# TensorE expert section: the four-turn register loop unrolled into straight-line code, with the large-count sections built after it

A Trainium2 kernel in raw Bass, reviewed for correctness before it was run.

## The reference

~~~python
import math
import jax, jax.numpy as jnp
from jax import lax
import numpy as np
D_MODEL = 2048
BATCH = 1
SEQ = 256
DEPTH = 1
N_ATT_HEADS = 8
HEAD_DIM = 128
ATT_WIDTH = N_ATT_HEADS * HEAD_DIM
DILATED_PATTERNS = ((128, 1), (512, 4), (2048, 16))
ATT_BLOCK = 128
N_SGU_GROUPS = 8
SGU_WIDTH = 1024
SGU_GROUP_DIM = SGU_WIDTH // N_SGU_GROUPS
SGU_CHUNK = 128
N_BRANCHES = 2
BRANCH_WIDTH = 1024
IN_COLS = 3 * ATT_WIDTH + 2 * SGU_WIDTH + N_BRANCHES * D_MODEL
N_REL_BUCKETS = 32
REL_MAX_DISTANCE = 2048
N_EXPERTS = 16
N_EXPERT_GROUPS = 4
EXPERTS_PER_GROUP = N_EXPERTS // N_EXPERT_GROUPS
TOP_K = 2
D_EXPERT = 1024
DEEPNORM_ALPHA = (2 * DEPTH) ** 0.25
DEEPNORM_BETA = (8 * DEPTH) ** -0.25
LN_EPS = 1e-5
N_MOD = 6
kernel_name = "hybrid_dilated_sgu_grouped_moe_deepnorm"
def layer_norm(x, g, b):
    xf = x.astype(jnp.float32)
    mu = xf.mean(-1, keepdims=True)
    var = jnp.mean(jnp.square(xf - mu), -1, keepdims=True)
    return ((xf - mu) * lax.rsqrt(var + LN_EPS)).astype(x.dtype) * g + b
def t5_causal_bucket(dist):
    max_exact = N_REL_BUCKETS // 2
    d_f = jnp.maximum(dist, 1).astype(jnp.float32)
    large = max_exact + (jnp.log(d_f / max_exact) / math.log(REL_MAX_DISTANCE / max_exact)
                         * (N_REL_BUCKETS - max_exact)).astype(jnp.int32)
    large = jnp.minimum(large, N_REL_BUCKETS - 1)
    return jnp.where(dist < max_exact, dist, large)
def dilated_window_attention(q, k, v, rel_bias, window, dilation):
    B, S, H, E = q.shape
    L = S // dilation
    span = window // dilation
    nb = -(-L // ATT_BLOCK)
    Lp = nb * ATT_BLOCK
    def to_classes(t):
        t = t.reshape(B, L, dilation, H, E).transpose(0, 2, 1, 3, 4)
        return jnp.pad(t, ((0, 0), (0, 0), (0, Lp - L), (0, 0), (0, 0)))
    qc, kc, vc = to_classes(q), to_classes(k), to_classes(v)
    qb = qc.reshape(B, dilation, nb, ATT_BLOCK, H, E)
    def windows(t):
        tp = jnp.pad(t, ((0, 0), (0, 0), (ATT_BLOCK, 0), (0, 0), (0, 0)))
        tp = tp.reshape(B, dilation, nb + 1, ATT_BLOCK, H, E)
        return jnp.concatenate([tp[:, :, :-1], tp[:, :, 1:]], axis=3)
    kw, vw = windows(kc), windows(vc)
    q_loc = jnp.arange(ATT_BLOCK)[:, None]
    k_loc = jnp.arange(2 * ATT_BLOCK)[None, :]
    delta = q_loc + ATT_BLOCK - k_loc
    band = (delta >= 0) & (delta <= span)
    bucket = t5_causal_bucket(jnp.maximum(delta, 0) * dilation)
    bias = jnp.transpose(rel_bias[bucket], (2, 0, 1)).astype(jnp.float32)
    k_abs = (jnp.arange(nb)[:, None] - 1) * ATT_BLOCK + k_loc
    mask = band[None] & (k_abs >= 0)[:, None, :]
    s = jnp.einsum('brnqhe,brnkhe->brnhqk', qb, kw).astype(jnp.float32) * (E ** -0.5) + bias
    s = jnp.where(mask[:, None], s, -jnp.inf)
    m = s.max(-1, keepdims=True)
    p = jnp.exp(s - m)
    denom = p.sum(-1, keepdims=True)
    o = jnp.einsum('brnhqk,brnkhe->brnqhe', (p / denom).astype(v.dtype), vw)
    lse = (m + jnp.log(denom))[..., 0]
    o = o.reshape(B, dilation, Lp, H, E)[:, :, :L].transpose(0, 2, 1, 3, 4).reshape(B, S, H, E)
    lse = lse.transpose(0, 1, 2, 4, 3).reshape(B, dilation, Lp, H)[:, :, :L]
    lse = lse.transpose(0, 2, 1, 3).reshape(B, S, H)
    return o, lse
def dilated_mixture(q, k, v, rel_bias):
    outs, lses = [], []
    for window, dilation in DILATED_PATTERNS:
        o, lse = dilated_window_attention(q, k, v, rel_bias, window, dilation)
        outs.append(o)
        lses.append(lse)
    wts = jax.nn.softmax(jnp.stack(lses, 0), axis=0)
    o = jnp.einsum('pbsh,pbshe->bshe', wts, jnp.stack(outs, 0).astype(jnp.float32))
    return o.astype(q.dtype)
def spatial_gating(z, ln_g, ln_b, w_s, b_s):
    B, S, _ = z.shape
    z = jax.nn.gelu(z)
    u, v = jnp.split(z, 2, axis=-1)
    nc = S // SGU_CHUNK
    v = v.reshape(B, nc, SGU_CHUNK, N_SGU_GROUPS, SGU_GROUP_DIM)
    v = layer_norm(v, ln_g.reshape(N_SGU_GROUPS, SGU_GROUP_DIM), ln_b.reshape(N_SGU_GROUPS, SGU_GROUP_DIM))
    causal = jnp.tril(jnp.ones((SGU_CHUNK, SGU_CHUNK), dtype=bool))
    w = jnp.where(causal[None], w_s, 0).astype(v.dtype)
    mixed = jnp.einsum('gts,bnsge->bntge', w, v) + b_s.T[:, :, None]
    return u * mixed.reshape(B, S, SGU_WIDTH)
def grouped_moe(h, router_w, router_b, w_gate, w_up, w_down):
    B, S, D = h.shape
    t = h.reshape(-1, D)
    logits = (t @ router_w).astype(jnp.float32) + router_b
    aff = jax.nn.softmax(logits, axis=-1)
    aff_g = aff.reshape(-1, N_EXPERT_GROUPS, EXPERTS_PER_GROUP)
    group_score = lax.top_k(aff_g, TOP_K)[0].sum(-1)
    best_group = jnp.argmax(group_score, axis=-1)
    in_group = jax.nn.one_hot(best_group, N_EXPERT_GROUPS, dtype=jnp.bool_)[:, :, None]
    masked = jnp.where(in_group, aff_g, -1.0).reshape(-1, N_EXPERTS)
    top_val, top_idx = lax.top_k(masked, TOP_K)
    top_w = top_val / top_val.sum(-1, keepdims=True)
    combine = jnp.sum(jax.nn.one_hot(top_idx, N_EXPERTS, dtype=jnp.float32) * top_w[..., None], axis=1)
    combine = combine.astype(t.dtype)
    y = jnp.zeros_like(t)
    for e in range(N_EXPERTS):
        hid = jax.nn.silu(t @ w_gate[e]) * (t @ w_up[e])
        y = y + combine[:, e:e + 1] * (hid @ w_down[e])
    return y.reshape(B, S, D)
def setup_inputs(seed: int = 0) -> dict:
    key = jax.random.key(seed)
    ks = jax.random.split(key, 24)
    nrm = lambda k, shape, s: jax.random.normal(k, shape, jnp.float32) * s
    D, L = D_MODEL, DEPTH
    return {
        'x': nrm(ks[0], (BATCH, SEQ, D), 1.0),
        'c': nrm(ks[1], (BATCH, D), 1.0),
        'rel_bias': nrm(ks[2], (N_REL_BUCKETS, N_ATT_HEADS), 0.5),
        'router_w': nrm(ks[3], (D, N_EXPERTS), D ** -0.5),
        'router_b': nrm(ks[4], (N_EXPERTS,), 0.01),
        'ada_w': nrm(ks[5], (L, D, N_MOD * D), D ** -0.5),
        'ada_b': nrm(ks[6], (L, N_MOD * D), 0.02),
        'w_in': nrm(ks[7], (L, D, IN_COLS), D ** -0.5),
        'sgu_ln_g': 1.0 + nrm(ks[8], (L, SGU_WIDTH), 0.02),
        'sgu_ln_b': nrm(ks[9], (L, SGU_WIDTH), 0.02),
        'sgu_w': nrm(ks[10], (L, N_SGU_GROUPS, SGU_CHUNK, SGU_CHUNK), SGU_CHUNK ** -0.5),
        'sgu_b': 1.0 + nrm(ks[11], (L, N_SGU_GROUPS, SGU_CHUNK), 0.02),
        'w_branch': nrm(ks[12], (L, N_BRANCHES, BRANCH_WIDTH, D), BRANCH_WIDTH ** -0.5),
        'w_out': nrm(ks[13], (L, D, D), DEEPNORM_BETA * D ** -0.5),
        'ln1_g': 1.0 + nrm(ks[14], (L, D), 0.02),
        'ln1_b': nrm(ks[15], (L, D), 0.02),
        'ln2_g': 1.0 + nrm(ks[16], (L, D), 0.02),
        'ln2_b': nrm(ks[17], (L, D), 0.02),
        'exp_w_gate': nrm(ks[18], (L, N_EXPERTS, D, D_EXPERT), D ** -0.5),
        'exp_w_up': nrm(ks[19], (L, N_EXPERTS, D, D_EXPERT), D ** -0.5),
        'exp_w_down': nrm(ks[20], (L, N_EXPERTS, D_EXPERT, D), DEEPNORM_BETA * D_EXPERT ** -0.5),
    }
def reference(x, c, rel_bias, router_w, router_b, ada_w, ada_b, w_in, sgu_ln_g, sgu_ln_b,
              sgu_w, sgu_b, w_branch, w_out, ln1_g, ln1_b, ln2_g, ln2_b,
              exp_w_gate, exp_w_up, exp_w_down):
    B, S, D = x.shape
    cond = jax.nn.silu(c)
    for l in range(DEPTH):
        mod = cond @ ada_w[l] + ada_b[l]
        sh1, sc1, g1, sh2, sc2, g2 = jnp.split(mod[:, None, :], N_MOD, axis=-1)
        xm = x * (1 + sc1) + sh1
        proj = xm @ w_in[l]
        q, k, v, z, gate_logits = jnp.split(
            proj, [ATT_WIDTH, 2 * ATT_WIDTH, 3 * ATT_WIDTH, 3 * ATT_WIDTH + 2 * SGU_WIDTH], axis=-1)
        hs = (B, S, N_ATT_HEADS, HEAD_DIM)
        y_att = dilated_mixture(q.reshape(hs), k.reshape(hs), v.reshape(hs), rel_bias)
        y_att = y_att.reshape(B, S, ATT_WIDTH)
        y_sgu = spatial_gating(z, sgu_ln_g[l], sgu_ln_b[l], sgu_w[l], sgu_b[l])
        branches = jnp.einsum('bspw,pwd->bspd', jnp.stack([y_att, y_sgu], axis=2), w_branch[l])
        gates = jax.nn.sigmoid(gate_logits.reshape(B, S, N_BRANCHES, D))
        mix = jnp.sum(gates * branches, axis=2) @ w_out[l]
        x = layer_norm(DEEPNORM_ALPHA * x + g1 * mix, ln1_g[l], ln1_b[l])
        hm = x * (1 + sc2) + sh2
        f = grouped_moe(hm, router_w, router_b, exp_w_gate[l], exp_w_up[l], exp_w_down[l])
        x = layer_norm(DEEPNORM_ALPHA * x + g2 * f, ln2_g[l], ln2_b[l])
    return x
_drawn_inputs = setup_inputs
def setup_inputs(seed=0):
    import zlib
    import numpy as np
    out = dict(_drawn_inputs(seed))
    spreads = {}
    factors = {'router_b': 8.0,
     'sgu_ln_g': 3.626,
     'sgu_ln_b': 8.0,
     'sgu_b': 3.578,
     'ln2_g': 2.903,
     'ln2_b': 2.827}
    for name, (base, spread) in spreads.items():
        noise = np.random.default_rng([zlib.crc32(name.encode()), seed]).standard_normal(out[name].shape)
        drawn = base * np.exp(spread * noise) if base else spread * noise
        out[name] = __import__('jax').numpy.asarray(drawn.astype(out[name].dtype))
    for name, factor in factors.items():
        out[name] = (out[name] * factor).astype(out[name].dtype)
    return out
~~~

## The kernel before

This version passed the check below.

Parts that the change does not touch are left out, as marked.

~~~python
from contextlib import ExitStack
import concourse.bass as bass
from concourse import mybir
F32 = mybir.dt.float32
I32 = mybir.dt.int32
ALU = mybir.AluOpType
ACT = mybir.ActivationFunctionType
AX_X = mybir.AxisListType.X
P = 128
D = 2048
T = 256
TT = T // P
KC = D // P
H = 8
G = 8
MOD = 6
NE = 16
NG = 4
F = 1024
PATTERNS = ((128, 1), (512, 4), (2048, 16))
BUCKETS = 32
ALPHA = 2.0 ** 0.25
EPS = 1e-5
QSCALE = float(P) ** -0.5
UW = 512
RING = 3
SLOT = KC * UW
CAP = 64
EXTRA = {1: (64, 32, 2), 2: (96, 32, 3), 3: (128, 64, 4), 4: (192, 64, 7)}
GRP = 4
TOE = 384
FAR = 1024.0
W_UNITS = ([("v", 0), ("v", 1), ("z", 0), ("q", 0), ("q", 1), ("k", 0), ("k", 1), ("u", 0), ("u", 1), ("z", 1)]
           + [(kind, j) for j in range(4) for kind in ("gate0", "gate1", "branch")]
           + [("out", j) for j in range(4)])
IN_COL = {"q": 0, "k": 1024, "v": 2048, "u": 3072, "z": 4096, "gate0": 5120, "gate1": 7168}
SH1, SC1, G1, SH2, SC2, G2 = range(MOD)
ADA_UNITS = [(m, j) for j in range(4) for m in (SC1, SH1)] + [(m, j) for m in (G1, SC2, SH2, G2) for j in range(4)]
ADA_FIRST = 8
ADA_EARLY_DVE = (3, 5, 7)
# ... lines 41 to 46 left out
BY_ROWS = 3
STREAM = []
# ... lines 49 to 54 left out
AT = {u: n for n, u in enumerate(STREAM)}
NFRONT = len(STREAM)
ODD_ROWS = (AT["rows", 1], AT["rows", 3])
def fills(n):
    return n // RING - sum(m <= n and m % RING == n % RING for m in ODD_ROWS)
NW = len(W_UNITS)
E_UNITS = 6
JOBS = [(i, m) for i, (kind, _) in enumerate(W_UNITS) for m in range(4 if kind == "branch" else 2)]
JOB = {im: n for n, im in enumerate(JOBS)}
# ... lines 64 to 69 left out
SCHEDULE = []
ADA_ROWS = {(1, 0): range(0, 6), (1, 1): range(6, 12), (0, 0): range(12, KC)}
_att = 0
for _i, (_kind, _j) in list(enumerate(W_UNITS))[BY_ROWS:]:
# ... lines 74 to 86 left out
    if _i == 11:
        SCHEDULE += [("mix", m) for m in range(4)]
def expert_at(g, le):
    return le % GRP * GRP + g + le // GRP
def strips(x):
# ... lines 92 to 104 left out
SUM_BANKS = (6, 7, 2, 3)
GATHER_JOBS = KC // 2 // len(SUM_BANKS)
HALF_NO = {sh: n for n, sh in enumerate(((0, 0), (0, 1), (1, 0), (2, 0), (2, 1), (3, 0), (4, 0), (5, 0)))}
HALVES = len(HALF_NO)
E_PLACES = 7
LOOP_SLOT = 104
TURN_HALVES = 2 * GRP * E_UNITS
def place_of(t, h):
    return (2 * t + h) % TURN_HALVES % E_PLACES
LAST_USE = [max(range(i, TURN_HALVES, E_PLACES)) for i in range(E_PLACES)]
def uses(i):
    return len(range(i, TURN_HALVES, E_PLACES))
BANK_JOBS = GATHER_JOBS + 2 * GRP
def program(nc, x_tok_d, x_T_d, c_T_d, rel_bias_d, router_w_d, router_b_d, ada_w_d, ada_b_d, ada_bT_d, w_in_d,
            sgu_g_d, sgu_b_d, sgu_wT_d, sgu_bias_d, w_branch_d, w_out_d, ln1_g_d, ln1_b_d, ln2_g_d, ln2_b_d,
            w_up_gate_d, w_down_d, square_d, slots_d, buckets_d, out_d):
    with ExitStack() as ctx:
        def sb(name, cols, dt=F32, parts=P):
            return ctx.enter_context(nc.sbuf_tensor(name, [parts, cols], dt))
        def sem(name):
            return ctx.enter_context(nc.semaphore(name))
# ... lines 126 to 153 left out
        psum = [ctx.enter_context(nc.psum_tensor(f"bank{i}", [P, 512], F32)) for i in range(8)]
# ... lines 155 to 226 left out
        toe_dram = nc.dram_tensor("toe_dram", (H, P, TOE), F32, kind="Internal")
        loaded = [[sem(f"ring{i}_half{h}_loaded") for h in range(2)] for i in range(RING)]
        slot_freed = sem("slot_seen_free_by_sp")
        extra_end = {mybir.EngineType.PE: sem("extra_section_end_pe"),
                     mybir.EngineType.Activation: sem("extra_section_end_act"),
                     mybir.EngineType.DVE: sem("extra_section_end_dve")}
        extras_added = sem("extra_tiles_added")
        last_place = sem("last_place_loaded")
# ... lines 235 to 305 left out
        routed = sem("routed")
        hot_ready = sem("hot_ready")
        hotw_ready = sem("hotw_ready")
        t_full = sem("turned_full")
        t_taken = sem("turned_taken")
        m_full = [sem(f"bank{b}_full") for b in SUM_BANKS]
        m_taken = [sem(f"bank{b}_taken") for b in SUM_BANKS]
        h_full = sem("h_full")
        h_silu = sem("h_silu")
        hid_ready = sem("hid_ready")
        y_full = sem("y_full")
        y_ready = sem("y_ready")
        x_pe = [None] + [sem(f"extra{x}_pe") for x in EXTRA]
        x_act = [None] + [sem(f"extra{x}_act") for x in EXTRA]
        x_dve = [None] + [sem(f"extra{x}_dve") for x in EXTRA]
        out_ready = sem("out_ready")
        block = ctx.enter_context(nc.Block())
# ... lines 323 to 357 left out
        def _(sp):
# ... lines 359 to 375 left out
            def load_bias():
                sp.wait_ge(s_toed, 16)
                blocks = bass.AP(toe_dram[:, :, :].tensor, P - 1, [[TOE - 1, P], [P * TOE, H], [1, T]])
                sp.dma_start(toep, blocks).then_inc(s_toe, 16)
            def load_gating():
# ... lines 381 to 418 left out
            load_unit_half(RING + 1, 1)
            for n, (kind, i) in list(enumerate(STREAM))[RING + 2:]:
                if kind != "rows":
                    unit_used(sp, n - RING)
                if kind == "rows":
                    for part, (dst, kind, width) in enumerate(zip(row_parts(n), ("v", "z"), (2, 1))):
                        if i >= 2:
                            sp.wait_ge(rows_used, 2 * (i - 2) + part + 1)
# ... lines 427 to 437 left out
            def load_half(g, t, h):
                e, s = expert_at(g, t // E_UNITS), t % E_UNITS
                part = slice(h * SLOT // 2, (h + 1) * SLOT // 2)
                src = w_up_gate_d[bass.ds(e, 1), s, :, part] if s < 4 else w_down_d[bass.ds(e, 1), s - 4, :, part]
                sp.dma_start(expert_half(t, h), src.rearrange("o p n -> p (o n)")).then_inc(expert_landed(t, h), 16)
            def half_multiplied(g, t, h):
# ... lines 444 to 456 left out
            load_half(0, RING, 0)
            with sp.Fori(0, NE // GRP - 1) as g:
                for i in range(E_PLACES, TURN_HALVES):
                    half_multiplied(g, (i - E_PLACES) // 2, (i - E_PLACES) % 2)
                    load_half(g, i // 2, i % 2)
                for i in (E_PLACES - 1, *range(E_PLACES - 1)):
                    half_multiplied(g, LAST_USE[i] // 2, LAST_USE[i] % 2)
                    load_half(g, GRP * E_UNITS + i // 2, i % 2)
            for i in range(E_PLACES, TURN_HALVES):
                half_multiplied(NE // GRP - 1, (i - E_PLACES) // 2, (i - E_PLACES) % 2)
                load_half(NE // GRP - 1, i // 2, i % 2)
            half_multiplied(NE // GRP - 1, LAST_USE[E_PLACES - 1] // 2, LAST_USE[E_PLACES - 1] % 2)
            sp.dma_start(ln2g, ln2_g_d.to_broadcast([P, D])).then_inc(s_ln2, 16)
            sp.dma_start(ln2b, ln2_b_d.to_broadcast([P, D])).then_inc(s_ln2, 16)
            for a in range(TT):
                for q in range(4):
                    cols = slice(q * 512, (q + 1) * 512)
                    sp.wait_ge(out_ready, 4 * a + q + 1)
                    sp.dma_start(out_d[a * P:(a + 1) * P, cols], acc[:, a, cols]).then_inc(s_out, 16)
            sp.wait_ge(s_out, 16 * 4 * TT)
        @block.gpsimd
        def _(pool):
            pool.memset(eps[:, :], EPS).then_inc(s_ones, 1)
            pool.memset(ones[:, :], 1.0).then_inc(s_ones, 1)
            pool.memset(cond_pad[:, :], 0.0).then_inc(s_pad, 1)
            pool.memset(ada_bias[:, :], 0.0).then_inc(s_biaspad, 1)
            pool.wait_ge(s_sguw, 16)
            w3 = sgu_wT[:, :].rearrange("p (g t) -> p g t", g=G)
            pool.affine_select(out=w3, in_=w3, compare_op=ALU.is_ge, fill=0.0, base=0,
                               pattern=[[0, G], [1, P]], channel_multiplier=-1).then_inc(causal, 1)
        def sum_bank(x, a, c):
            spare = psum[4] if x == 4 else psum[EXTRA[x][2]]
            four = (psum[6], psum[7], psum[4] if strips(x) == 4 else psum[5], spare)
            if strips(x) == 4:
                if a is None:
                    return four[c][:, :].rearrange("p (a n) -> p a n", a=TT)
                return four[c][:, a * 256:(a + 1) * 256]
            return four[2 * a + c][:, :]
        def few_tokens(eng, name, count, body, announced=None):
            here = nc.cur_bb
            jump = eng.br_cond(count > EXTRA[1][0], on_true=f"{name}_more", on_false=f"{name}_few")
            if announced is not None:
                jump.branch_hint(announced)
            nc.switch_bb(f"{name}_few", parent=here)
            body(())
            eng.br(f"{name}_end")
            nc.switch_bb(f"{name}_end", parent=here)
            return here
        announcing = (mybir.EngineType.PE,)
        def leave(eng, label, announced):
            jump = eng.br(label)
            if announced is not None:
                jump.branch_hint(announced)
        def more_tokens(eng, name, kind, count, here, body):
            more = nc.body(f"{name}_more", parent=here, valid_engines=[kind])
            with more:
                above = nc.cur_bb
                eng.br_cond(count > EXTRA[2][0], on_true=f"{name}_over_two", on_false=f"{name}_one_extra")
                nc.switch_bb(f"{name}_one_extra", parent=above)
                announced = eng.mark_branch_hint_location() if kind in announcing else None
                body((1,))
                eng.sem_inc(extra_end[kind], 1)
                leave(eng, f"{name}_end", announced)
                nc.switch_bb(f"{name}_over_two", parent=above)
                above = nc.cur_bb
                eng.br_cond(count > EXTRA[3][0], on_true=f"{name}_all_extra", on_false=f"{name}_two_extra")
                nc.switch_bb(f"{name}_two_extra", parent=above)
                announced = eng.mark_branch_hint_location() if kind in announcing else None
                body((1, 2))
                eng.sem_inc(extra_end[kind], 1)
                leave(eng, f"{name}_end", announced)
                nc.switch_bb(f"{name}_all_extra", parent=above)
                announced = eng.mark_branch_hint_location() if kind in announcing else None
                body((1, 2, 3, 4))
                eng.sem_inc(extra_end[kind], 1)
                leave(eng, f"{name}_end", announced)
        def bank_of(x, n):
            return psum[n] if x == 0 else psum[EXTRA[x][2]]
        def expert_pe(pe, mm, g, le, xs):
            ne = g * GRP + le
            def tokens(x, k):
                return xe[:, k, le * CAP:(le + 1) * CAP] if x == 0 else xx[x][:, k, :]
            def gate_up(x, j, half, ks=range(8)):
                parts = [expert_half(le * E_UNITS + 2 * j + half, h).rearrange("p (k u n) -> p k u n", k=4, u=2)
                         for h in range(2)]
                n, m = P // strips(x), 512 // strips(x)
                for k in ks:
                    w = parts[k // 4]
                    for c in range(strips(x)):
                        last = nc.tensor.matmul(bank_of(x, j)[n * c:n * c + n, 0:2 * m], tokens(x, 8 * half + k),
                                                w[:, k % 4, :, m * c:m * c + m],
                                                start=(half == 0 and k == 0), stop=(half == 1 and k == 7),
                                                tile_position=(0, n * c), skip_group_check=True)
                return last
            def down(x, q, ks):
# ... lines 552 to 568 left out
            def add_up(of, q):
# ... lines 570 to 572 left out
                for a in range(TT):
                    for c in range(2):
                        b = 2 * a + c
                        pe.wait_ge(m_taken[b], g * BANK_JOBS + GATHER_JOBS + 2 * of + q + 1)
                        scatter(psum[SUM_BANKS[b]][:, :], back0[of % 2], 0, ysb[q], c, a).then_inc(m_full[b], 1)
            def turn_weights():
                pe.wait_ge(hotw_ready, ne + 1)
# ... lines 580 to 582 left out
            def extra(sec):
                def run(x):
                    xp, xa, xd = x_pe[x], x_act[x], x_dve[x]
                    R, C = rounds(x), strips(x)
# ... lines 587 to 594 left out
                    def gather(q):
                        for a in range(TT):
                            for c in range(C):
                                col = c * (D // C) + q * 512
                                last = nc.tensor.matmul(own[n * c:n * c + n, :], hotx[:, a, 0:n],
                                                        x1[:, a, col:col + 512], start=(a == 0), stop=(a == TT - 1),
                                                        tile_position=(0, n * c), skip_group_check=True)
                        last.then_inc(xp, 1)
# ... lines 603 to 659 left out
            if le == 0:
                for b in range(len(SUM_BANKS)):
                    pe.wait_ge(m_taken[b], g * BANK_JOBS + GATHER_JOBS + 1)
            if xs:
                if le > 0:
                    add_up(le - 1, 0)
                    add_up(le - 1, 1)
                    for b in range(len(SUM_BANKS)):
                        pe.wait_ge(m_taken[b], g * BANK_JOBS + GATHER_JOBS + 2 * le + 1)
                turn_weights()
            first, last = range(4), range(4, 8)
# ... lines 671 to 675 left out
            loaded_half(0, 0)
            if len(xs) == 1:
                extra("gather")(1)
                pe.wait_ge(y_ready, ne * 2 + 1)
# ... lines 680 to 682 left out
                extra("A")(1)
            elif len(xs) == 2:
                extra("gather")(1)
                pe.wait_ge(y_ready, ne * 2 + 1)
# ... lines 687 to 730 left out
            loaded_half(4, 0)
            if len(xs) > 2:
                for x in xs:
                    extra("turn E")(x)
                    extra("E")(x)
                    extra("add E")(x)
            pe.wait_ge(t_taken, ne * 3 + 3)
            if len(xs) == 1:
                extra("turn E")(1)
                down(0, 0, range(2))
                extra("E")(1)
                down(0, 0, range(2, 3))
            elif len(xs) == 2:
                extra("turn E")(1)
                down(0, 0, range(1))
# ... lines 746 to 754 left out
            down(0, 0, range(3, 4)).then_inc(half_used, 1)
            if 0 < len(xs) < 3:
                extra("add E")(1)
            pe.wait_ge(t_taken, ne * 3 + 4)
            loaded_half(4, 1)
            down(0, 0, last).then_inc(y_full, 1)
            if len(xs) == 2:
                extra("add E")(2)
            loaded_half(5, 0)
            for x in xs:
                extra("F")(x)
                if len(xs) > 2:
                    extra("add F")(x)
            down(0, 1, first).then_inc(half_used, 1)
            if 0 < len(xs) < 3:
                extra("add F")(1)
            loaded_half(5, 1)
# ... lines 772 to 774 left out
            down(0, 1, last).then_inc(y_full, 1)
            if len(xs) == 2:
                extra("add F")(2)
            if le == GRP - 1:
# ... lines 779 to 785 left out
        def _(pe):
            def mm(out, lhsT, rhs, start, stop):
                return nc.tensor.matmul(out, lhsT, rhs, start=start, stop=stop)
            def ada_step(a):
# ... lines 790 to 800 left out
                if m in (G1, G2):
                    last = mm(psum[7][:, :], ones[:, :], src, True, True)
                else:
                    for c in range(4):
                        last = mm(psum[7][:, c:c + 1], src[:, c * P:(c + 1) * P], ones[:, 0:1], True, True)
                last.then_inc(ada_sum, 1)
            def ada_multiply(a):
# ... lines 808 to 818 left out
            def first_multiply(c):
                pe.wait_ge(first_ada[c], 32)
                if c > 0:
                    pe.wait_ge(first_acc, c)
                for half, m in enumerate((SC1, SH1)):
                    w = slot(AT["ada", ADA_UNITS.index((m, 0))])[:, c * KC * P:(c + 1) * KC * P]
                    w = w.rearrange("p (k n) -> p k n", n=P)
# ... lines 826 to 834 left out
            def first_step(c):
# ... lines 836 to 841 left out
                for half in range(2):
                    last = mm(psum[7][:, half:half + 1], ada_row[c % 2][:, half * P:(half + 1) * P], ones[:, 0:1],
                              True, True)
                if c < 3:
# ... lines 846 to 848 left out
            def first_rows_part(c, jobs):
                wv, wz = row_parts(AT["rows", 0])
                for i, m in jobs:
                    w = wz[:, 0, c * UW:(c + 1) * UW] if i == 2 else wv[:, i, c * UW:(c + 1) * UW]
                    last = mm(psum[job_bank(JOB[i, m])][:, :], xmT[:, c, m * P:(m + 1) * P], w, c == 0, False)
                return last
            row_jobs = [(i, m) for i in range(BY_ROWS) for m in range(TT)]
            first_multiply(0)
            pe.wait_ge(s_rel, 32)
            pe.wait_ge(s_relone, 1)
            mm(psum[5][0:H, 0:TOE], rel[:, :], buckets, True, True).then_inc(s_toep, 1)
            pe.wait_ge(s_ones, 2)
            pe.wait_ge(s_const, 32)
# ... lines 862 to 879 left out
            for r in range(1, 4):
                half_loaded(pe, AT["rows", r], 0)
                wv, wz = row_parts(AT["rows", r])
                for i in range(BY_ROWS):
                    w = (wz[:, 0, :] if i == 2 else wv[:, i, :]).rearrange("p (k n) -> p k n", k=4)
                    for m in range(TT):
# ... lines 886 to 889 left out
                        if (i, m) == (2, 0):
                            half_loaded(pe, AT["rows", r], 1)
                        for kk in range(4):
                            if i == 0 and m == 0:
                                pe.wait_ge(xm_ready, 4 * r + kk + 1)
                            last = mm(psum[job_bank(JOB[i, m])][:, :], xmT[:, 4 * r + kk, m * P:(m + 1) * P],
                                      w[:, kk, :], False, r == 3 and kk == 3)
                        if r == 3:
                            last.then_inc(job_full, 1)
# ... lines 899 to 902 left out
            def part(i, m, h):
# ... lines 904 to 920 left out
                if kind == "branch":
                    src = attT if h == 0 else uT
                    for k in range(8):
                        last = mm(bank[:, h * T:(h + 1) * T], w[:, 8 * h + k, m * P:(m + 1) * P], src[:, k, :],
                                  k == 0, k == 7)
                elif by_rows:
                    src = mixT if kind == "out" else xmT
                    for k in range(8 * h, 8 * h + 8):
                        last = mm(bank[:, :], src[:, k, m * P:(m + 1) * P], w[:, k, :], k == 0, k == KC - 1)
                else:
                    c = 2 * m + h
                    for k in range(KC):
                        if c == 0 and k == 8:
                            half_loaded(pe, n, 1)
                        last = mm(bank[:, h * T:(h + 1) * T], w[:, k, c * P:(c + 1) * P], xmT[:, k, :],
                                  k == 0, k == KC - 1)
                if h == 1:
                    last.then_inc(job_full, 1)
            def att(s):
                if s < H:
                    if s == 0:
                        pe.wait_ge(act_emptied, 14)
                    else:
                        pe.wait_ge(sc_taken, s)
                    mm(psum[4][:, 0:P], qT[:, s, 0:P], kT[:, s, 0:P], True, True)
                    mm(psum[4][:, P:3 * P], qT[:, s, P:T], kT[:, s, :], True, True).then_inc(sc_full, 1)
                if 1 <= s <= H:
                    pe.wait_ge(p_norm, s)
# ... lines 949 to 954 left out
                if s >= 2:
# ... lines 956 to 959 left out
                    ptb = pTs[h % 2]
                    mm(psum[6][:, 0:T], v[:, 0, h * P:(h + 1) * P], ptb[:, 0:T], True, False)
                    mm(psum[6][:, P:T], v[:, 1, h * P:(h + 1) * P], ptb[:, T:3 * P], False, True).then_inc(o_full, 1)
            def mix(m):
                a = m // 2
# ... lines 965 to 973 left out
                for q in range(4):
                    grp = 4 * (m % 2) + q
                    out = bank[:, q * P:(q + 1) * P]
                    last = mm(out, zv[:, a, grp * P:(grp + 1) * P], sgu_wT[:, grp * P:(grp + 1) * P], True, True)
                last.then_inc(mix_full, 1)
            def turn_x1(a, m):
                pe.wait_ge(x1_ready, 4 * a + m + 1)
                if a > 0:
                    pe.wait_ge(xt_taken[0], m + 1)
                for kk in range(4):
                    k = 4 * m + kk
                    last = nc.tensor.transpose(psum[4 + m][:, kk * P:(kk + 1) * P], x1[:, a, k * P:(k + 1) * P], ident)
                last.then_inc(xt_full, 1)
            def logits(a, m):
                if (a, m) == (1, 3):
                    pe.wait_ge(xt_taken[1], 1)
                else:
                    pe.wait_ge(xt_taken[0], 4 * a + m + 1)
                for k in range(4 * m, 4 * m + 4):
                    last = mm(psum[a][0:NE, 0:P], router_w[:, k * NE:(k + 1) * NE], hmT[:, k, a * P:(a + 1) * P],
                              k == 0, k == KC - 1)
                if m == 3:
                    last.then_inc(lg_full, 1)
            for step in SCHEDULE:
                if step == ("part", NW - 1, 1, 1):
                    for m in range(3):
                        turn_x1(0, m)
                if step[0] == "part":
                    part(*step[1:])
                elif step[0] == "att":
                    att(step[1])
                elif step[0] == "ada":
                    ada_step(step[1])
                elif step[0] == "mix":
                    mix(step[1])
            turn_x1(0, 3)
            pe.wait_ge(s_router, 48)
            for m in range(4):
                logits(0, m)
            for m in range(3):
                turn_x1(1, m)
            logits(1, 0)
            turn_x1(1, 3)
            for m in range(1, 4):
                logits(1, m)
            pe.wait_ge(lg_copied, TT)
            for a in range(TT):
                last = nc.tensor.transpose(psum[4][:, a * NE:(a + 1) * NE], lgT[:, a * P:(a + 1) * P], ident[0:NE, 0:NE])
            last.then_inc(lg_turned, 1)
            pe.wait_ge(mask_ready, 1)
            mm(psum[5][:, 0:NE], upper, mask[:, 0:NE], True, True)
            mm(psum[5][:, NE:2 * NE], ones[:, :], mask[:, 0:NE], True, False)
            mm(psum[5][:, NE:2 * NE], upper, mask[:, NE:2 * NE], False, True)
            mm(psum[5][:, 2 * NE:3 * NE], ones[:, :], mask[:, 0:NE], True, False)
            mm(psum[5][:, 2 * NE:3 * NE], ones[:, :], mask[:, NE:2 * NE], False, True).then_inc(place_full, 1)
            pe.wait_ge(routed, 1)
            kinds = [mybir.EngineType.PE]
            turn_no = nc.alloc_registers("expert_turn", engines=kinds)
            nc.regs_mov(turn_no, 0)
            pe.addr_align(bass.FETCH_BLOCK_INSTRUCTIONS, offset=LOOP_SLOT, max_nops=0)
            nc.br("pe_expert_turn", engines=kinds)
            with nc.body("pe_expert_turn", valid_engines=kinds):
                g = nc.snap(turn_no, min_val=0, max_val=NE // GRP - 1)
                large_announced = pe.mark_branch_hint_location()
                pe.wait_ge(hot_ready, g + 1)
                for m in range(KC // 2):
                    b = m % len(SUM_BANKS)
                    pe.wait_ge(m_taken[b], g * BANK_JOBS + m // len(SUM_BANKS) + 1)
                    for kk in range(2):
                        k = 2 * m + kk
                        for a in range(TT):
                            last = mm(psum[SUM_BANKS[b]][:, kk * T:(kk + 1) * T], x1[:, a, k * P:(k + 1) * P],
                                      hot[:, a, :, :].rearrange("p e s -> p (e s)"), a == 0, a == TT - 1)
                    last.then_inc(m_full[b], 1)
                asked = []
                for le in range(GRP):
                    if le == 1:
                        back_announced = pe.mark_branch_hint_location()
                    count = pe.value_load(counts[0:1, bass.ds(expert_at(g, le), 1)], min_val=0, max_val=T)
                    here = few_tokens(pe, f"pe{le}", count, lambda xs: expert_pe(pe, mm, g, le, xs),
                                      large_announced if le == 0 else None)
                    asked.append((count, here))
                nc.regs_alu(turn_no, turn_no, 1, op=mybir.AluOpType.add)
                pe.br_lt(turn_no, NE // GRP, on_true="pe_expert_turn", on_false="pe_experts_end").branch_hint(back_announced)
            nc.switch_bb("pe_experts_end")
            for le, (count, here) in enumerate(asked):
                more_tokens(pe, f"pe{le}", mybir.EngineType.PE, count, here, lambda xs: expert_pe(pe, mm, g, le, xs))
        def expert_act(act, g, le, xs):
            ne = g * GRP + le
            def take_turned(x, j):
                C = strips(x)
                out = hidT[x][:, 4 * j:4 * j + 4, :].rearrange("p (c a) s -> p a c s", c=C)
                return act.activation(out, psum[5][:, 0:4 // C * P].rearrange("p (a c s) -> p a c s", a=4 // C, c=C),
                                      ACT.Copy)
            def extra(sec):
                def run(x):
                    xp, xa = x_pe[x], x_act[x]
                    own = bank_of(x, 0)
                    def p(event):
                        return ne * pe_count(x, "all") + pe_count(x, event)
                    def a_(event):
                        return ne * act_count(x, "all") + act_count(x, event)
                    if sec == "A":
                        for q in range(rounds(x)):
                            act.wait_ge(xp, ne * pe_count(x, "all") + 2 * q + 1)
                            act.activation(passing, own[:, :], ACT.Copy).then_inc(xa, 1)
                        act.wait_ge(xp, p("oneT"))
                        act.activation(back[x].rearrange("p a t -> p (a t)"), psum[5][:, 0:2 * P], ACT.Copy)\
                           .then_inc(xa, 1)
                        act.wait_ge(xa, a_("oneT"))
                    elif sec in "BD":
                        event = "h0" if sec == "B" else "h1"
                        act.wait_ge(xp, p(event))
                        act.activation(hidx[x], own[:, 0:512 // strips(x)], ACT.Silu).then_inc(xa, 1)
                        act.wait_ge(xa, a_(event))
                    else:
                        act.wait_ge(xp, p("t0" if sec == "C" else "t1"))
                        take_turned(x, 0 if sec == "C" else 1).then_inc(xa, 1)
                        act.wait_ge(xa, a_("t0" if sec == "C" else "all"))
                return run
            def extras(sec):
                for x in xs:
                    extra(sec)(x)
            def take_weights():
                act.wait_ge(t_full, ne * 3 + 1)
                act.activation(back0[le % 2].rearrange("p a t -> p (a t)"), psum[5][:, 0:2 * P], ACT.Copy)\
                   .then_inc(t_taken, 1)
            if xs:
                take_weights()
            extras("A")
            for j, (one, two) in enumerate((("B", "C"), ("D", "E"))):
                extras(one)
                act.wait_ge(h_full, ne * 2 + 1 + j)
# ... lines 1107 to 1116 left out
        def _(act):
# ... lines 1118 to 1208 left out
            for step in SCHEDULE:
# ... lines 1210 to 1218 left out
                if step == ("mix", 3):
                    act.wait_ge(sc_taken, H)
                    act.wait_ge(z_ready, 1)
                    load(x1, x_tok_d.rearrange("(a p) d -> p a d", p=P), s_x)
                    act.wait_ge(mix_full, 4)
                    load(ln1g, ln1_g_d.to_broadcast([P, D]), s_ln1)
# ... lines 1225 to 1229 left out
            def modulate(a, m):
                act.wait_ge(xt_full, 4 * a + m + 1)
                for kk in range(4):
                    k = 4 * m + kk
                    ins = act.activation(hmT[:, k, a * P:(a + 1) * P], psum[4 + m][:, kk * P:(kk + 1) * P], ACT.Identity,
                                         scale=modcol[:, 2 * KC + k:2 * KC + k + 1],
                                         bias=modcol[:, 3 * KC + k:3 * KC + k + 1])
# ... lines 1237 to 1251 left out
            for a in range(TT):
                act.activation(acc[:, a, :], x1[:, a, :], ACT.Copy, scale=ALPHA).then_inc(acc_ready, 1)
            act.wait_ge(routed, 1)
            with nc.Fori(0, NE // GRP, engines=[mybir.EngineType.Activation], hint_back_edge=True) as g:
                for m in range(KC // 2):
                    b = m % len(SUM_BANKS)
                    act.wait_ge(m_full[b], g * BANK_JOBS + m // len(SUM_BANKS) + 1)
                    for kk in range(2):
                        k = 2 * m + kk
                        ins = act.activation(xe[:, k, :], psum[SUM_BANKS[b]][:, kk * T:(kk + 1) * T], ACT.Identity,
                                             scale=modcol[:, 2 * KC + k:2 * KC + k + 1],
                                             bias=modcol[:, 3 * KC + k:3 * KC + k + 1])
                    ins.then_inc(m_taken[b], 1)
                asked = []
                for le in range(GRP):
                    count = act.value_load(counts[0:1, bass.ds(expert_at(g, le), 1)], min_val=0, max_val=T)
                    here = few_tokens(act, f"act{le}", count, lambda xs: expert_act(act, g, le, xs))
                    asked.append((count, here))
            for a in range(TT):
                root(TT, a)
            for le, (count, here) in enumerate(asked):
                more_tokens(act, f"act{le}", mybir.EngineType.Activation, count, here,
                            lambda xs: expert_act(act, g, le, xs))
        @block.vector
        def _(dve):
# ... lines 1277 to 1315 left out
            def ada_part(a, ks):
# ... lines 1317 to 1323 left out
                if gain and ks[0] == 0:
                    dve.wait_ge(s_bias, 16)
                    link(dve.tensor_scalar(dst, ada_bias[:, :], ident[:, 4 * m + j:4 * m + j + 1], None, ALU.mult))
                w = slot(AT["ada", a]).rearrange("p (k n) -> p k n", n=UW)
                for k in ks:
                    if k == 8:
                        half_loaded(dve, AT["ada", a], 1)
                    if k == 0 and not gain:
                        ins = dve.tensor_scalar(dst, w[:, 0, :], condT[:, 0:1], None, ALU.mult)
                    else:
                        ins = dve.scalar_tensor_tensor(out=dst, in0=w[:, k, :], scalar=condT[:, k:k + 1], in1=dst,
# ... lines 1335 to 1342 left out
            for c in range(4):
                if c < 3:
                    dve.wait_ge(first_sum, c + 1)
                else:
                    dve.wait_ge(ada_sum, 2)
                for half, m in enumerate((SC1, SH1)):
                    ins = dve.scalar_tensor_tensor(out=modcol[:, half * KC + c:half * KC + c + 1],
                                                   in0=psum[7][:, half:half + 1], scalar=1.0 if m == SC1 else 0.0,
# ... lines 1351 to 1454 left out
            for step in SCHEDULE:
# ... lines 1456 to 1465 left out
                elif step == ("ada", len(ADA_UNITS) - 1):
                    dve.wait_ge(ada_outa, len(ADA_UNITS) - ADA_FIRST)
                    dve.scalar_tensor_tensor(out=modcol[:, 2 * KC:3 * KC], in0=modcol[:, 2 * KC:3 * KC], scalar=1.0,
                                             in1=ada_bT[:, SC2 * KC:(SC2 + 1) * KC], op0=ALU.add, op1=ALU.add)
# ... lines 1470 to 1532 left out
            link(dve.tensor_scalar(place, place, FAR, None, ALU.add))
            dve.tensor_copy(counts[:, :], psum[5][:, 2 * NE:3 * NE]).then_inc(routed, 1)
            dve.wait_ge(routed, 1)
            dve.wait_ge(acc_ready, TT)
# ... lines 1537 to 1546 left out
            def mark_tokens(g, first):
                for le in range(GRP):
                    for a in range(TT):
                        ins = dve.tensor_scalar(hot[:, a, le, :], slots[:, 0:CAP], chosen(expert_at(g, first + le), a), None,
                                                ALU.is_equal)
                ins.then_inc(hot_ready, 1)
            def turn_of_experts(g, more):
                def expert_dve(ne, e, le, xs):
                    def extra(sec):
                        def run(x):
                            xp, xa, xd = x_pe[x], x_act[x], x_dve[x]
                            R, C = rounds(x), strips(x)
# ... lines 1559 to 1623 left out
                    def add_up(of, q):
                        for b in range(len(SUM_BANKS)):
                            dve.wait_ge(m_taken[b], g * BANK_JOBS + GATHER_JOBS + 2 * of + q + 1)
                        for a in range(TT):
                            for c in range(2):
                                b = 2 * a + c
                                dve.wait_ge(m_full[b], g * BANK_JOBS + GATHER_JOBS + 2 * of + q + 1)
                                add(psum[SUM_BANKS[b]], q, a, c).then_inc(m_taken[b], 1)
                    if xs and le > 0:
                        add_up(le - 1, 0)
# ... lines 1634 to 1650 left out
                    if le == GRP - 1:
# ... lines 1652 to 1654 left out
                        for b in range(len(SUM_BANKS)):
                            dve.wait_ge(m_taken[b], g * BANK_JOBS + GATHER_JOBS + 2 * le + 3)
                    for x in EXTRA:
                        if x not in xs:
# ... lines 1659 to 1691 left out
_OUT = (1, T, D)
def kernel(**inputs):
# ... lines 1694 to 1744 left out
    args = {k + "_d": nc.dram_tensor("in_" + k, t.shape, F32, kind="ExternalInput").ap() for k, t in arrays.items()}
    out = nc.dram_tensor("out", (T, D), F32, kind="ExternalOutput").ap()
# ... lines 1747 to 1750 left out
~~~

## The change

The TensorE program ran its four expert turns as a hardware loop on a turn register. The change unrolls them in Python, so `g` is a plain integer: semaphore targets and the `counts` address become constants, and the turn register, its increment and the backward branch disappear. Each of the sixteen experts gets its own labels `pe{g}_{le}`. Its out-of-line sections for more than 64 tokens are built after all the straight-line code. The prefetch announcement for a turn's first large section is kept per turn in `large_announced`.

~~~diff
--- before.py
+++ after.py
@@ -502,8 +502,9 @@
             eng.br(f"{name}_end")
             nc.switch_bb(f"{name}_end", parent=here)
             return here
         announcing = (mybir.EngineType.PE,)
+        large_announced = {}
         def leave(eng, label, announced):
             jump = eng.br(label)
             if announced is not None:
                 jump.branch_hint(announced)
@@ -1027,38 +1028,33 @@
             mm(psum[5][:, 2 * NE:3 * NE], ones[:, :], mask[:, 0:NE], True, False)
             mm(psum[5][:, 2 * NE:3 * NE], ones[:, :], mask[:, NE:2 * NE], False, True).then_inc(place_full, 1)
             pe.wait_ge(routed, 1)
             kinds = [mybir.EngineType.PE]
-            turn_no = nc.alloc_registers("expert_turn", engines=kinds)
-            nc.regs_mov(turn_no, 0)
             pe.addr_align(bass.FETCH_BLOCK_INSTRUCTIONS, offset=LOOP_SLOT, max_nops=0)
-            nc.br("pe_expert_turn", engines=kinds)
-            with nc.body("pe_expert_turn", valid_engines=kinds):
-                g = nc.snap(turn_no, min_val=0, max_val=NE // GRP - 1)
-                large_announced = pe.mark_branch_hint_location()
-                pe.wait_ge(hot_ready, g + 1)
-                for m in range(KC // 2):
-                    b = m % len(SUM_BANKS)
-                    pe.wait_ge(m_taken[b], g * BANK_JOBS + m // len(SUM_BANKS) + 1)
-                    for kk in range(2):
-                        k = 2 * m + kk
-                        for a in range(TT):
-                            last = mm(psum[SUM_BANKS[b]][:, kk * T:(kk + 1) * T], x1[:, a, k * P:(k + 1) * P],
-                                      hot[:, a, :, :].rearrange("p e s -> p (e s)"), a == 0, a == TT - 1)
-                    last.then_inc(m_full[b], 1)
+            nc.br("pe_experts", engines=kinds)
+            with nc.body("pe_experts", valid_engines=kinds):
                 asked = []
-                for le in range(GRP):
-                    if le == 1:
-                        back_announced = pe.mark_branch_hint_location()
-                    count = pe.value_load(counts[0:1, bass.ds(expert_at(g, le), 1)], min_val=0, max_val=T)
-                    here = few_tokens(pe, f"pe{le}", count, lambda xs: expert_pe(pe, mm, g, le, xs),
-                                      large_announced if le == 0 else None)
-                    asked.append((count, here))
-                nc.regs_alu(turn_no, turn_no, 1, op=mybir.AluOpType.add)
-                pe.br_lt(turn_no, NE // GRP, on_true="pe_expert_turn", on_false="pe_experts_end").branch_hint(back_announced)
-            nc.switch_bb("pe_experts_end")
-            for le, (count, here) in enumerate(asked):
-                more_tokens(pe, f"pe{le}", mybir.EngineType.PE, count, here, lambda xs: expert_pe(pe, mm, g, le, xs))
+                for g in range(NE // GRP):
+                    large_announced[g] = pe.mark_branch_hint_location()
+                    pe.wait_ge(hot_ready, g + 1)
+                    for m in range(KC // 2):
+                        b = m % len(SUM_BANKS)
+                        pe.wait_ge(m_taken[b], g * BANK_JOBS + m // len(SUM_BANKS) + 1)
+                        for kk in range(2):
+                            k = 2 * m + kk
+                            for a in range(TT):
+                                last = mm(psum[SUM_BANKS[b]][:, kk * T:(kk + 1) * T], x1[:, a, k * P:(k + 1) * P],
+                                          hot[:, a, :, :].rearrange("p e s -> p (e s)"), a == 0, a == TT - 1)
+                        last.then_inc(m_full[b], 1)
+                    for le in range(GRP):
+                        e = expert_at(g, le)
+                        count = pe.value_load(counts[0:1, e:e + 1], min_val=0, max_val=T)
+                        here = few_tokens(pe, f"pe{g}_{le}", count, lambda xs: expert_pe(pe, mm, g, le, xs),
+                                          large_announced[g] if le == 0 else None)
+                        asked.append((g, le, count, here))
+                for g, le, count, here in asked:
+                    more_tokens(pe, f"pe{g}_{le}", mybir.EngineType.PE, count, here,
+                                lambda xs: expert_pe(pe, mm, g, le, xs))
         def expert_act(act, g, le, xs):
             ne = g * GRP + le
             def take_turned(x, j):
                 C = strips(x)
~~~

## The check

The check is the build for the chip, then a run in the instruction-level simulator with its race detector on. The run must end, and the outputs must be finite and agree with the reference within bounds. The ways it can end:

A. it passes
B. a data race: two accesses to the same memory (SBUF, PSUM or DRAM) that nothing orders, a PSUM bank conflict among them
C. a semaphore race: a wait that different increments can meet, or an increment or clear that is not ordered with a wait and can change what the wait sees
D. deadlock or hang: instructions wait on each other for ever, whether the build finds the cycle, the simulator stops, or the run times out
E. NaN or inf turns up in an output or on the way
F. wrong values: finite, but they differ from the reference by more than the check allows
G. a read of memory that was never written or still holds another tile's data, or an access out of bounds
H. the build refuses the kernel: no space, an operand or instruction that the hardware rules do not allow, or a check of the builder such as low-precision accumulation
I. the chip stops the program with an error

## The review, before the run

**Semaphore counts.** The old `g` ran 0 to 3 in a register, and the new one runs over `range(NE // GRP)`, the same values. `hot_ready` is awaited at 1 to 4. `m_taken[b]` is awaited at `g * BANK_JOBS + m // len(SUM_BANKS) + 1`, with GATHER_JOBS = 2 and BANK_JOBS = 10, so a turn starts at 1, 11, 21 or 31. Per bank, each turn still increments `m_full` twice for the gather and eight times for the sums. ACT, DVE and SP keep their loops and formulas, so the pairing is unchanged.

**Buffers.** `xe`, `hot`, `back0`, the weight places and the eight PSUM banks are used in the same order behind the same waits. On the intended path there is no new writer or reader.

**Indices.** `expert_at(g, le)` for le < 4 gives `4 * le + g`, from 0 to 15. `counts[0:1, e:e + 1]` reads the column that the dynamic slice read, still after `pe.wait_ge(routed, 1)`.

**Closures.** Both lambdas capture `g` and `le`, but `few_tokens` and `more_tokens` call them at once. The second loop rebinds both names from `asked`, so late binding does no harm.

**Labels and hints.** `pe{g}_{le}` is unique and cannot meet `act{le}`. Each `large_announced[g]` mark stands in the same basic block as the branch that takes it.

**Numerics.** Matmuls, start/stop flags and dtypes are the same.

**Block structure: least trust.** The old loop's last block closed with `pe.br_lt(..., on_true="pe_expert_turn", on_false="pe_experts_end")`. After the `with`, `nc.switch_bb("pe_experts_end")` opened a new block for the rest of the TensorE program. Both are gone.

In the new code the last `few_tokens` leaves the builder in `pe3_3_end`, and nothing is emitted into that block. The `more_tokens` bodies go into blocks of their own and branch back to their `_end` labels.

The older code tells what `nc.body` does on leaving. `more_tokens` finishes in `{name}_all_extra`, after an unconditional branch. Yet in the old TensorE and ACT programs it is the last thing built, and the end of the engine's section still had to be reachable. So `nc.body` most likely restores the block that was current on entry.

Leaving `nc.body("pe_experts")` then returns to the block already closed by `nc.br("pe_experts", engines=kinds)`. Whatever ends the engine's section lands behind that branch, where it is dead. `pe3_3_end` is left empty, with no successor.

If the body does not restore, the end lands behind the branch in `pe3_3_all_extra`, and `pe3_3_end` is open again. Under either reading no visible line takes TensorE from its last expert to the end of the block.

A builder that checks terminators refuses this. If it falls through in creation order, control enters `pe0_0_more` after the last expert and runs old experts again with every wait already met. That would appear as a race or an endless run. If TensorE simply stops, the others may wait at the end of the block.

**Registers.** `asked` now holds 16 `count` values that stay live until `more_tokens` compares them; before it held 4. Announcement marks rise from 4 × 3 + 2 = 14 to 16 × 3 + 4 = 52. If each mark or count keeps its own register, the pool may run out at build time.

**Placement.** `pe.addr_align(bass.FETCH_BLOCK_INSTRUCTIONS, offset=LOOP_SLOT, max_nops=0)` keeps offset 104, while `nc.regs_mov(turn_no, 0)` before it was removed. If `max_nops=0` acts as an assertion, the position is now off by one instruction. This too would fail in the build.

What could save the change is a builder that closes open blocks by itself at the end of an engine's section. No shown line says that it does.

A 29%, B 7%, C 3%, D 20%, E 1%, F 2%, G 1%, H 36%, I 1%.

Forecast: H

## The result

The version failed with a data race.

~~~text
PsumBankConflict: PSUM bank conflict (core 0): PE WRITE(bank2) and the earlier DVE READ(bank2) both use PSUM bank 2, partitions 0-31, and nothing orders them: the earlier instruction is DVE instruction #914 and engine PE is only synchronized with DVE instructions through #911. Two engines may not access one 2048-byte PSUM bank within the same 32-partition quadrant at the same time, reads included and whether or not their bytes overlap (here partitions 0-127 on DVE and 0-31 on PE): the bank is one single-ported RAM per partition and the hardware does not arbitrate. On trn2 the NEFF runs to completion and NRT reports TRAINIUM_NC_ERROR_TYPE_PSUM_COLLISION (NRT_EXEC_COMPLETED_WITH_ERR, code 1004), a colliding read can return corrupted data and a colliding Activation or DVE write is mostly dropped; measured for every pairing of a PE write, an Activation read or write and a DVE read or write in one block, clean across quadrants and across banks. Order the two with a semaphore wait, or put them on different banks. (neuron-cc's scheduler fences such pairs, in a pass concourse does not run; Tile serializes the accesses to each PSUM bank.)
Prior Instruction I-40015 : DVE TensorTensor wait:S[bank2_full]>=40 out=[dt.float32@region_a_set+3072:[[4096, 128], [1, 512]]] in=[dt.float32@bank2_set:[[512, 128], [1, 512]], dt.float32@region_a_set+3072:[[4096, 128], [1, 512]]] op=AluOpType.add  update:S[bank2_taken]++1
Current Instruction I-6003 :  PE Matmult wait:S[extra1_dve]>=1 out=[dt.float32@bank2_set:[[512, 32], [1, 512]]] in=[dt.float32@region_x_set:[[4096, 128], [1, 512]], dt.float32@region_e_set+768:[[2048, 128], [1, 32]]] start_tensor_calc=True stop_tensor_calc=False tile_size=(128, 32) tile_position=(0, 0) 
~~~

## The repair

A later version passed the same check. Against the failing version:

~~~diff
--- before.py
+++ after.py
@@ -1045,21 +1045,23 @@
                                 last = mm(psum[SUM_BANKS[b]][:, kk * T:(kk + 1) * T], x1[:, a, k * P:(k + 1) * P],
                                           hot[:, a, :, :].rearrange("p e s -> p (e s)"), a == 0, a == TT - 1)
                         last.then_inc(m_full[b], 1)
                     for le in range(GRP):
                         e = expert_at(g, le)
                         count = pe.value_load(counts[0:1, e:e + 1], min_val=0, max_val=T)
                         here = few_tokens(pe, f"pe{g}_{le}", count, lambda xs: expert_pe(pe, mm, g, le, xs),
                                           large_announced[g] if le == 0 else None)
                         asked.append((g, le, count, here))
-                for g, le, count, here in asked:
-                    more_tokens(pe, f"pe{g}_{le}", mybir.EngineType.PE, count, here,
-                                lambda xs: expert_pe(pe, mm, g, le, xs))
+                nc.br("pe_experts_end", engines=kinds)
+            nc.switch_bb("pe_experts_end")
+            for g, le, count, here in asked:
+                more_tokens(pe, f"pe{g}_{le}", mybir.EngineType.PE, count, here,
+                            lambda xs: expert_pe(pe, mm, g, le, xs))
         def expert_act(act, g, le, xs):
             ne = g * GRP + le
             def take_turned(x, j):
                 C = strips(x)
                 out = hidT[x][:, 4 * j:4 * j + 4, :].rearrange("p (c a) s -> p a c s", c=C)
                 return act.activation(out, psum[5][:, 0:4 // C * P].rearrange("p (a c s) -> p a c s", a=4 // C, c=C),
                                       ACT.Copy)
             def extra(sec):
                 def run(x):
~~~

## Why

The fault is in how the basic blocks are joined. The old TensorE loop ended with `pe.br_lt(..., on_true="pe_expert_turn", on_false="pe_experts_end")`, and `nc.switch_bb("pe_experts_end")` then opened a block for the rest. The change deletes both. Unrolling makes the backward jump needless, but that branch was also the only exit after the last expert.

In the new code the last `few_tokens` leaves the builder in `pe3_3_end`. No visible line emits anything there, so nothing shown gives the block a successor. The `more_tokens` calls then create the out-of-line sections, inside the same `nc.body`, beginning with `pe0_0_more`.

The message shows where TensorE went.

- The DVE read waits for `S[bank2_full]>=40`. `SUM_BANKS = (6, 7, 2, 3)` puts bank 2 at b = 2, so a = 1, c = 0.
- The target in `add_up` is `g * BANK_JOBS + GATHER_JOBS + 2 * of + q + 1`. With BANK_JOBS = 2 + 8 = 10, the value 40 is 30 + 2 + 6 + 1 + 1: g = 3, of = 3, q = 1. This is the last sum of the last expert.
- TensorE raises that semaphore ten times per turn: m = 2 and m = 6 of the gather, then two for each of four experts. Forty increments mean that all sixteen experts were behind it.
- The TensorE write waits only for `S[extra1_dve]>=1`. Targets of the extra tiles grow with `ne`, as the ACT code shows, so 1 belongs to ne = 0. Its shape is the first matmul of `gather` for tile 1: 32 output partitions, 512 columns, start true, stop false. `EXTRA[1]` is `(64, 32, 2)`, so its bank is 2.

So after its last expert TensorE entered the large-count section of expert 0. The guard there, `pe.wait_ge(m_taken[b], g * BANK_JOBS + GATHER_JOBS + 1)` at g = 0, asks for 3. That was met long before, and so was `extra1_dve` at 1. No wait covers DVE's last adds; the tool says TensorE is synchronized with DVE only through #911, while the read is #914.

The wait arithmetic is not at fault. On the intended path every target is right; the section's waits were reached after the last expert, out of place, when their targets had already been met.

The repair emits `nc.br("pe_experts_end", engines=kinds)` while `pe3_3_end` is current, which gives that block its successor. `nc.switch_bb("pe_experts_end")` opens the target, and the `more_tokens` loop moves behind it, as in the old version. TensorE now has a way out after the last expert, and in the printed code the one branch into a large section is the conditional jump in `few_tokens`. This cures the cause: no wait is added, yet the conflict is gone because the stray matmul is no longer executed.

The repaired version keeps the per-turn `large_announced`, the sixteen `count` values, the label names, the constant `counts` slice and the `addr_align` line. So they were not enough to cause the failure.

Several things are not settled. The new branch and the move of `more_tokens` were made together, so whether the branch and its block would be enough with `more_tokens` still inside the body is not run. The rule by which the builder orders an open block before `pe0_0_more` is not shown, only the outcome; nor is it shown what closes `pe_experts_end`, which has no visible terminator in the old and the repaired version. Which variant of the section ran, with one, two or four extra tiles, cannot be told. Had the detector been silent, the section's last branch leads to `pe0_0_end`, so TensorE could run the experts again, possibly without end; that too is not run.

## On a chip

It can fail there too, if the chip's program has the same block order, which no chip run here shows, and if the two accesses meet in time. The Trainium skill's PSUM page says that a TensorE write meeting a VectorE read in one bank and quadrant is not arbitrated: the run ends with status 1004 and the read may return wrong data. By the code, TensorE could also repeat old experts and raise semaphores past their counts.

## The review in hindsight

The review found the place and the mechanism but chose another letter. It saw that `pe3_3_end` is "left empty, with no successor", and wrote that on a fall-through "control enters `pe0_0_more` after the last expert and runs old experts again with every wait already met. That would appear as a race or an endless run."

The step that went wrong is the weight put on "A builder that checks terminators refuses this." No shown line supports such a check. The old code does not support one either: after `nc.switch_bb("pe_experts_end")` nothing visible is emitted into that block or closes it, and that version passed, so the builder accepted a block with no visible terminator. The fears about registers and alignment added to H on the same kind of guess.

The fall-through branch was then not followed. Its early PSUM writes include the tile-1 gather into bank 2, from `EXTRA[1] = (64, 32, 2)`. Bank 2 is also in `SUM_BANKS`, and DVE is still adding from it at target 40. The guard at g = 0 asks for 3. That arithmetic puts a bank conflict ahead of any endless run, yet B received 7% and D 20%.

The checks of the semaphore targets, closures and labels were right.

## What to carry to other kernels

When a hardware loop is unrolled into straight-line blocks, list the last instruction of every block and name its successor; the removed back branch may have been the only exit past out-of-line sections. When a block is open, follow the fall-through with real semaphore values. Waits whose absolute targets have already been reached do not block, so the first shared PSUM bank written there can already conflict with a late reader on another engine.
